# A change to a kernel

A Trainium2 kernel in Tile. Each change is traced through the code before it is run; then its result is given, and at the end why.

## The inputs

From the reference program:

~~~python
D_MODEL = 2048
BATCH = 1
SEQ = 512
DEPTH = 1
PLE_DIM = 256
HEAD_DIM = 128
ATTN_HEADS = 8
RET_HEADS = 8
ATTN_WIDTH = ATTN_HEADS * HEAD_DIM
RET_WIDTH = RET_HEADS * HEAD_DIM
MIX_WIDTH = ATTN_WIDTH + RET_WIDTH
IN_COLS = 3 * ATTN_WIDTH + 4 * RET_WIDTH
D_FF = -(-(8 * D_MODEL) // (3 * 256)) * 256
MOBA_BLOCK = 256
MOBA_TOPK = 3
MOBA_Q_CHUNK = 32
RET_CHUNK = 128
ROPE_THETA = 10000.0
RMS_EPS = 1e-6
NEG_INF = -1e30
kernel_name = "hymba_moba_retnet_hybrid_layer"
_drawn_inputs = setup_inputs
def setup_inputs(seed: int = 0) -> dict:
    key = jax.random.key(seed)
    ks = jax.random.split(key, 20)
    f32 = jnp.float32
    nrm = lambda k, shape, fan: jax.random.normal(k, shape, f32) * (fan ** -0.5)
    gain = lambda k, shape: 1.0 + 0.05 * jax.random.normal(k, shape, f32)
    return {
        "x": jax.random.normal(ks[0], (BATCH, SEQ, D_MODEL), f32),
        "p": jax.random.normal(ks[1], (DEPTH, BATCH, SEQ, PLE_DIM), f32),
        "g_mix": gain(ks[2], (DEPTH, D_MODEL)),
        "w_in": nrm(ks[3], (DEPTH, D_MODEL, IN_COLS), D_MODEL),
        "q_norm": gain(ks[4], (DEPTH, HEAD_DIM)),
        "k_norm": gain(ks[5], (DEPTH, HEAD_DIM)),
        "g_ret": gain(ks[6], (DEPTH, RET_WIDTH)),
        "w_o": nrm(ks[7], (DEPTH, MIX_WIDTH, D_MODEL), MIX_WIDTH),
        "g_ffn": gain(ks[8], (DEPTH, D_MODEL)),
        "w_gate": nrm(ks[9], (DEPTH, D_MODEL, D_FF), D_MODEL),
        "w_up": nrm(ks[10], (DEPTH, D_MODEL, D_FF), D_MODEL),
        "w_down": nrm(ks[11], (DEPTH, D_FF, D_MODEL), D_FF),
        "g_ple": gain(ks[12], (DEPTH, D_MODEL)),
        "w_ple_gate": nrm(ks[13], (DEPTH, D_MODEL, D_MODEL), D_MODEL),
        "b_ple_gate": 0.01 * jax.random.normal(ks[14], (DEPTH, D_MODEL), f32),
        "w_ple_proj": nrm(ks[15], (DEPTH, PLE_DIM, D_MODEL), PLE_DIM),
    }
def setup_inputs(seed=0):
    import zlib
    import numpy as np
    out = dict(_drawn_inputs(seed))
    spreads = {}
    factors = {'q_norm': 8.0, 'k_norm': 8.0, 'g_ret': 2.746, 'g_ple': 23.881, 'b_ple_gate': 200.0}
    for name, (base, spread) in spreads.items():
        noise = np.random.default_rng([zlib.crc32(name.encode()), seed]).standard_normal(out[name].shape)
        drawn = base * np.exp(spread * noise) if base else spread * noise
        out[name] = __import__('jax').numpy.asarray(drawn.astype(out[name].dtype))
    for name, factor in factors.items():
        out[name] = (out[name] * factor).astype(out[name].dtype)
    return out
~~~

## The kernel

This version passes the check below. Parts that the changes do not touch are left out, as marked.

~~~python
import math
from contextlib import ExitStack
import numpy as np
import concourse.bass as bass
import concourse.tile as tile
from concourse import mybir
from concourse._compat import with_exitstack
F32 = mybir.dt.float32
F32R = mybir.dt.float32r
BF16 = mybir.dt.bfloat16
AF = mybir.ActivationFunctionType
ALU = mybir.AluOpType
AX = mybir.AxisListType
P = 128
T = 512
D = 2048
NB = T // P
NC = D // P
NS = D // 512
HD = 128
NPAIR = 4
DFF = 5632
FS = DFF // 512
EPS = 1e-6
NEG = -1e30
SCALE = 1.0 / math.sqrt(HD)
@with_exitstack
def layer_kernel(ctx, tc, x, xT, pT, g_mix, wqk, w_vg, qk_norm, g_ret, w_ow, g_ffn,
# ... lines 29 to 31 left out
    PSUM = bass.MemoryType.PSUM
    def pool(name, bufs=1, side="left", **kw):
        return tc.tile_pool(name=name, bufs=bufs, side=side, reuse_waits="tile", **kw)
    consts = ctx.enter_context(tc.tile_pool(name="consts", bufs=1))
    stat = ctx.enter_context(tc.tile_pool(name="stat", bufs=4))
    rawq = ctx.enter_context(tc.tile_pool(name="rawq", bufs=4))
    wq = ctx.enter_context(tc.tile_pool(name="wq", bufs=3))
    tp_p = ctx.enter_context(tc.tile_pool(name="tp_p", bufs=2, space=PSUM))
    dram = ctx.enter_context(tc.tile_pool(name="dram", bufs=1, space=bass.MemoryType.DRAM))
    def split(H, L, src, scale=None):
        if scale is None:
            nc.scalar.activation(H, src, AF.Copy)
            nc.vector.tensor_tensor(L, src, H.bitcast(F32), op=ALU.subtract)
        else:
            nc.scalar.activation(H, src, AF.Copy, scale=scale)
            nc.vector.scalar_tensor_tensor(L, src, scale, H.bitcast(F32),
                                           op0=ALU.mult, op1=ALU.subtract)
    in_order = [False]
    def matmul(*args, **kw):
        ins = nc.tensor.matmul(*args, **kw)
        if in_order[0]:
            tc.keep_in_program_order(ins)
    def transpose(o, a):
        ins = nc.tensor.transpose(o, a, ident)
        if in_order[0]:
            tc.keep_in_program_order(ins)
    def mm3(o, aH, aL, bH, bL, start, stop, goes_on=False):
        matmul(o, aH, bH, start=start, stop=False, skip_group_check=goes_on)
        matmul(o, aH, bL, start=False, stop=False, skip_group_check=goes_on)
        matmul(o, aL, bH, start=False, stop=stop, skip_group_check=goes_on)
    def sub(o, a, b):
        nc.vector.tensor_tensor(o, a, b, op=ALU.subtract)
    def plus(o, a, b):
        nc.vector.tensor_tensor(o, a, b, op=ALU.add)
    def power(dst, src, n):
        nc.gpsimd.tensor_tensor(dst, src, neghalf[:, :1].to_broadcast([P, n]), op=ALU.pow)
    def rstd_of(ssq, r):
        nc.vector.tensor_reduce(r, ssq, axis=AX.X, op=ALU.add)
        nc.vector.tensor_scalar(r, r, 1.0 / D, EPS, op0=ALU.mult, op1=ALU.add)
        power(r, r, NB)
    def over_partitions(r):
        tp = tp_p.tile([P, T], F32, name="tp", tag="tp")
        for b in range(NB):
            transpose(tp[:, b * P:(b + 1) * P], r[:, b:b + 1].to_broadcast([P, P]))
        return tp
    ident = consts.tile([P, P], F32)
    neghalf = consts.tile([P, 1], F32)
    gm = consts.tile([P, NC], F32)
    gf = consts.tile([P, NC], F32)
    gp = consts.tile([P, NC], F32)
    gr = consts.tile([P, 8], F32)
    nc.vector.memset(neghalf, -0.5)
    nc.scalar.dma_start(gm, g_mix)
    ssq = [stat.tile([P, NB, NS], F32, name=f"ssq{i}", bufs=1) for i in range(3)]
    rstd = [stat.tile([P, NB], F32, name=f"rstd{i}", bufs=1) for i in range(3)]
    ORDER = ["1", "5", "6", "3", "7", "2", "4"]
    def kept(name, n):
        return {p: dram.tile([P, n + 2 if p == "4" and n == 4 else n, 2, 256], F32R, name=f"{name}_{p}")
                for p in ORDER}
    KG = [8, 8, 6]
# ... lines 92 to 95 left out
    xd = [[dram.tile([P, NS, T], F32, name=f"x{i}_{b}") for b in range(NB)] for i in range(4)]
    ppd = [dram.tile([P, NS, T], F32, name=f"pp_{b}") for b in range(NB)]
    vd = [dram.tile([P, NB, 2, 1024], F32R, name=f"v_{i}") for i in range(2)]
    sgd = dram.tile([P, NB, 1024], F32, name="sg")
    BANK = {"1": "X", "5": "Z", "6": "Y", "3": "Z", "7": "Y", "2": "X", "4": "Y"}
    OPENS = "1564"
    SOURCE = {"1": "11", "5": "11", "6": "11", "3": "22", "7": "12", "2": "21", "4": "11"}
    QUARTER = {"3": (0, 1), "7": (1, 1), "2": (0, 0), "4": (1, 0)}
# ... lines 104 to 106 left out
    pools = {}
    def later(n, fn):
        due.setdefault(now[0] + n, []).append(fn)
    def run(before=lambda i: None):
        i = -3
        while i < len(steps) or due:
            now[0] = i
            before(i)
            for n, act in ((2, "extract"), (3, "add"), (0, "multiply")):
                if 0 <= i + n < len(steps):
                    g, p, u = steps[i + n]
                    getattr(g, act)(p, u)
            for fn in due.pop(i, []):
                fn()
            i += 1
        steps.clear()
    def ev_tile(tag, bufs=2, shape=(P, T), name=None, dt=F32):
        return pools["ev"].tile(list(shape), dt, name=name or tag, tag=tag, bufs=bufs)
    def factors(a0, a1, sink):
        lo, hi = slice(0, 256), slice(256, 512)
        t = [ev_tile("t", 2, (P, 2, 256)) for _ in range(2)]
        s1, s2, s3, s4 = t[0][:, 0], t[0][:, 1], t[1][:, 0], t[1][:, 1]
        made = {"1": a0[:, lo], "5": s1, "6": s2, "3": s4, "7": s3, "2": a1[:, lo], "4": a1[:, hi]}
        first = {"5": lambda: sub(s1, a0[:, hi], a1[:, hi]), "6": lambda: sub(s2, a0[:, lo], s1),
                 "3": lambda: sub(s4, a1[:, lo], s2), "7": lambda: sub(s3, a1[:, hi], s2)}
        for p in ORDER:
            if p in first:
                first[p]()
            H, L, end = sink(p)
            split(H, L, made[p])
            end()
    def into(tiles, k):
        return lambda p: (tiles[p][:, k, 0, :], tiles[p][:, k, 1, :], lambda: None)
    def spill(where, k, wait=1):
        def sink(p):
            o = ev_tile("o", 4, (P, 2, 256), dt=F32R)
            store = lambda: nc.sync.dma_start(where[p][:, k].bitcast(F32), o.bitcast(F32))
            return o[:, 0, :], o[:, 1, :], lambda: later(wait, store) if wait else store()
        return sink
    def factor_tile(p):
        return pools.get("s" + p, pools["s"]).tile(
            [P, 8, 2, 256], F32R, name="s" + p, tag="s" + p)
    def reload(tiles, where, n, wait={}):
        def go(p):
            tiles[p] = factor_tile(p)
            nc.sync.dma_start(tiles[p][:, :n].bitcast(F32), where[p][:, :n].bitcast(F32))
            if n == 4 and p == "4":
                nc.sync.dma_start(tiles[p][:, 6:].bitcast(F32), where[p][:, 4:].bitcast(F32))
        return lambda p: later(wait[p], lambda: go(p)) if p in wait else go(p)
    class Group:
        def __init__(self, src, units, tiles, evac, order=None, after=lambda p: None, ready=lambda p, u: None):
            self.src, self.units, self.tiles, self.evac = src, units, tiles, evac
            self.after, self.ready = after, ready
            self.raw, self.bank, self.w, self.next = {}, {}, {}, None
            self.left = {p: len(units) for p in ORDER}
            steps.extend((self, p, u) for p, u in
                         (order or [(p, u) for p in ORDER for u in range(len(units))]))
        def load(self, q, u):
            t = rawq.tile([P, 2, T], F32, name="raw", tag={"11": "l1", "12": "bd"}.get(q, "c"))
            nc.sync.dma_start(t, self.src(int(q[0]) - 1, int(q[1]) - 1, self.units[u]))
            self.raw[q, u] = t
        def load_next(self, q, u):
            if self.next is not None:
                n, m = len(self.units), len(self.next.units)
                for v in [u] + (list(range(n, m)) if u == n - 1 else []):
                    if v < m:
                        self.next.load(q, v)
        def add(self, p, u):
            r = lambda q: self.raw[q, u]
            if p == "5":
                plus(r("11"), r("11"), r("12"))
            elif p == "6":
                plus(r("11"), r("11"), r("22"))
            elif p == "7":
                plus(r("12"), r("12"), r("22"))
                self.load("21", u)
            elif p == "4":
                plus(r("11"), r("11"), r("21"))
                self.load_next("22", u)
        def extract(self, p, u):
            wh = wq.tile([P, 2, T], F32R, name="wh", tag="wh")
            wl = wq.tile([P, 2, T], F32R, name="wl", tag="wl")
            split(wh, wl, self.raw[SOURCE[p], u])
            self.w[p, u] = wh, wl
            if p == "4":
                self.load_next("11", u)
            elif p == "7":
                self.load_next("12", u)
            self.ready(p, u)
        def multiply(self, p, u):
# ... lines 197 to 199 left out
            if first:
                self.bank[k] = [pools.get("chain" + k, pools["chain"]).tile([P, T], F32, name=k + str(b), tag=k + str(b))
# ... lines 202 to 213 left out
    def chained(groups):
        for a, b in zip(groups, groups[1:]):
            a.next = b
        for q in ("11", "12", "22"):
            for u in range(len(groups[0].units)):
                groups[0].load(q, u)
    def evacuate(finish, ahead=None):
        def evac(g, p):
            X, Y, Z = (g.bank.get(k) for k in "XYZ")
            quarter = QUARTER.get(p)
            early = [ahead(*quarter, b) if quarter and ahead else None for b in range(2)]
            def go():
                if p == "1":
                    g.e1 = [ev_tile("e1") for _ in range(2)]
                elif p == "5":
                    g.e5 = [ev_tile("e5") for _ in range(2)]
                elif p == "6":
                    g.v = [ev_tile("v") for _ in range(2)]
                for b in range(2):
                    if p == "1":
                        nc.scalar.activation(g.e1[b], X[b], AF.Copy)
                    elif p == "5":
                        nc.scalar.activation(g.e5[b], Z[b], AF.Copy)
                    elif p == "6":
                        sub(g.v[b], Y[b], g.e1[b])
                    elif p == "3":
                        plus(g.v[b], Z[b], g.v[b])
                        finish(*quarter, b, g.v[b], early[b])
                    elif p == "7":
                        sub(g.e1[b], Y[b], g.e1[b])
                        plus(g.e5[b], g.e5[b], g.e1[b])
                        finish(*quarter, b, g.e5[b], early[b])
                    elif p == "2":
                        finish(*quarter, b, X[b], early[b])
                    elif p == "4":
                        sub(g.e1[b], Y[b], g.e1[b])
                        finish(*quarter, b, g.e1[b], early[b])
            later(1 if p == "5" else 2, go)
        return evac
    def chunk_of(get, k):
        tp = tp_p.tile([P, T], F32, name="tp", tag="tp")
        for b in range(NB):
            transpose(tp[:, b * P:(b + 1) * P], get(b)[:, k * P:(k + 1) * P])
        return tp
    def to_factors(get, k0, sink, gain=None):
        tps = [chunk_of(get, k) for k in (k0, k0 + 1)]
        a1 = ev_tile("A")
        if gain is None:
            nc.scalar.activation(a1, tps[1], AF.Copy)
            factors(tps[0], a1, sink)
        else:
            a0 = ev_tile("A")
            nc.scalar.activation(a0, tps[0], AF.Copy, scale=gain(k0))
            nc.scalar.activation(a1, tps[1], AF.Copy, scale=gain(k0 + 1))
            factors(a0, a1, sink)
    def residual(n, i, units, old, new, turn):
        outs = {}
        def ahead(th, nh, b):
            t = ev_tile("g", 4, name="xin")
            nc.sync.dma_start(t, old(2 * th + b, 2 * n + nh))
            return t
        def finish(th, nh, b, part, t):
            tb = 2 * th + b
            s = 2 * n + nh
            o = t if (th, nh) == (0, 0) else part
            plus(o, part, t)
            later(1, lambda: nc.sync.dma_start(new(tb, s), o))
            if turn is None:
                return
            j, gain, where, tiles = turn
            sq = ev_tile("A", name="sq")
            nc.scalar.activation(sq, o, AF.Square, accum_out=ssq[j][:, tb, s:s + 1])
            outs[tb, nh] = o
            if len([k for k in outs if k[1] == nh]) < NB:
                return
            for u in range(2):
# ... lines 290 to 294 left out
                wait = 1 + 2 * u if n == 0 else units - 2 + u if nh else 1 + u
                later(wait, lambda u=u, sink=sink: to_factors(
                    lambda b: outs[b, nh], 2 * u, sink, lambda c: gain[:, 4 * s + c:4 * s + c + 1]))
            if n == 1 and nh == 0:
# ... lines 299 to 304 left out
    h = hp.tile([P, NC, 2, T], F32R, name="h", tag="h")
# ... lines 306 to 315 left out
    pools["chain"] = chain_ctx.enter_context(pool("chain", space=PSUM))
    zeros = ev_tile("o", 4, name="zeros", dt=BF16)
    nc.vector.memset(zeros, 0.0)
    warm = ev_tile("v", name="warm")
    nc.scalar.activation(warm[:, :P], zeros[:, :P], AF.Copy)
    idle = tp_p.tile([P, T], F32, name="tp", tag="tp")
    for _ in range(10):
        nc.tensor.matmul(idle, zeros[:, :P], zeros, start=True, stop=True)
    class Plain:
        def __init__(self):
            self.raw, self.w = {}, {}
            steps.extend((self, "q", u) for u in range(NC // 2))
        def load(self, u):
            self.raw[u] = rawq.tile([P, 2, T], F32, name="raw", tag="l1" if u < 4 else "c")
            nc.sync.dma_start(self.raw[u], wqk[0, u])
        def add(self, p, u):
            pass
        def extract(self, p, u):
            self.w[u] = [wq.tile([P, 2, T], F32R, name=n, tag=n) for n in ("wh", "wl")]
            split(*self.w[u], self.raw[u])
        def multiply(self, p, u):
            if u == 0:
                self.acc = [pools["chain"].tile([P, T], F32, name=k, tag=k) for k in ("Y0", "Y1", "Z0", "Z1")]
            wh, wl = self.w.pop(u)
            for b in range(NB):
                at = slice(b * P, (b + 1) * P)
                for c in range(2):
                    k = 2 * u + c
                    mm3(self.acc[b], h[:, k, 0, at], h[:, k, 1, at], wh[:, c, :], wl[:, c, :], k == 0, k == NC - 1)
            if u == NC // 2 - 1:
                later(1, self.evac)
        def evac(self):
            for b in range(NB):
                t = ev_tile("o", 4, name="z0")
                nc.scalar.activation(t, self.acc[b], AF.Copy)
                nc.sync.dma_start(zd[b], t)
    zd = [dram.tile([P, T], F32, name=f"z_{b}") for b in range(NB)]
    first = Plain()
    def h_chunk(k, tag="o", bufs=4):
        t = ev_tile(tag, bufs, name="x")
        nc.sync.dma_start(t, xT[k * P:(k + 1) * P, :])
        nc.scalar.activation(t, t, AF.Copy, scale=gm[:, k:k + 1])
        return t
    def first_factors(k):
        a = [h_chunk(2 * k + c, ("e1", "e5")[c], 2) for c in range(2)]
        lo, hi = slice(0, 256), slice(256, 512)
        t = [ev_tile("v", name="t", shape=(P, 2, 256)) for _ in range(2)]
        s1, s2, s3, s4 = t[0][:, 0], t[0][:, 1], t[1][:, 0], t[1][:, 1]
        sub(s1, a[0][:, hi], a[1][:, hi])
        sub(s2, a[0][:, lo], s1)
        split(s_h["5"][:, k, 0, :], s_h["5"][:, k, 1, :], s1)
        split(s_h["6"][:, k, 0, :], s_h["6"][:, k, 1, :], s2)
        sub(s4, a[1][:, lo], s2)
        sub(s3, a[1][:, hi], s2)
        split(s_h["3"][:, k, 0, :], s_h["3"][:, k, 1, :], s4)
        split(s_h["7"][:, k, 0, :], s_h["7"][:, k, 1, :], s3)
    def values(i):
        def finish(th, nh, b, part, _):
            tb = 2 * th + b
            H = ev_tile("o", 4, name="vH", dt=F32R)
            L = ev_tile("o", 4, name="vL", dt=F32R)
            split(H, L, part, rstd[0][:, tb:tb + 1])
            for k, t in enumerate((H, L)):
                later(1, lambda k=k, t=t: nc.sync.dma_start(
                    vd[i][:, tb, k, nh * T:(nh + 1) * T].bitcast(F32), t.bitcast(F32)))
        return evacuate(finish)
    def gates():
        def finish(th, nh, b, part, _):
            tb = 2 * th + b
            s = ev_tile("o", 4, name="sg") if (th, nh) == (0, 0) else part
            nc.scalar.activation(s, part, AF.Silu, scale=rstd[0][:, tb:tb + 1])
            later(1, lambda: nc.sync.dma_start(sgd[:, tb, nh * T:(nh + 1) * T], s))
        return evacuate(finish)
    kinds = [values(0), values(1), gates()]
# ... lines 390 to 392 left out
    nc.sync.dma_start(gf, g_ffn)
    nc.sync.dma_start(gp, g_ple)
    nc.sync.dma_start(gr, g_ret)
    def beside(i):
        if -2 <= i < NC // 2 - 2:
            for k in (2 * i + 4, 2 * i + 5):
                t = h_chunk(k)
                split(h[:, k, 0, :], h[:, k, 1, :], t)
            first.load(i + 2)
        if 4 <= i < 4 + NC // 2:
            first_factors(i - 4)
        for at, q in ((3, "11"), (6, "12"), (8, "22")):
            if at <= i < at + 4:
                groups[0].load(q, i - at)
        if 7 <= i < 23:
            b, s = divmod(i - 7, NS)
            t = ev_tile("o", 4, name="xn")
            nc.sync.dma_start(t, x[b * P:(b + 1) * P, s * T:(s + 1) * T])
            sq = ev_tile("o", 4, name="sq")
            nc.scalar.activation(sq, t, AF.Square, accum_out=ssq[0][:, b, s:s + 1])
        elif i == 23:
            rstd_of(ssq[0], rstd[0])
    run(beside)
    s_ctx.close()
    ev_ctx.close()
    chain_ctx.close()
    mix_ctx = ctx.enter_context(ExitStack())
    ap = mix_ctx.enter_context(pool("ap", side="right"))
    pools["ev"] = ev2 = mix_ctx.enter_context(pool("ev_mix", side="right"))
    acc_ctx = ctx.enter_context(ExitStack())
# ... lines 423 to 426 left out
    slot = [0]
    pieces = {}
    def at_slot(n, fn):
        pieces.setdefault(slot[0] + n, []).append(fn)
    def tick():
        slot[0] += 1
        for fn in pieces.pop(slot[0], []):
            fn()
    def rp_tile(name, shape=(P, T)):
        return ev2.tile(list(shape), F32, name=name, tag="rp", bufs=4)
    def rm_tile(name, shape=(P, T), dt=F32):
        return ev2.tile(list(shape), dt, name=name, tag="rm", bufs=4)
    hT = [(h[:, k, 0, :], h[:, k, 1, :]) for k in range(NC)]
    tags = ["l1", "bd", "c"]
    stream = [wqk[i, u] for i in range(1, 2 * NPAIR) for u in range(NC // 2)] + [pT] + [w_pp[n] for n in range(NS)]
    ready = []
    def weights():
        while stream and len(ready) < (3 if len(stream) > NS - 1 else 2):
            tags.append(tags.pop(0))
            raw = rawq.tile([P, 2, T], F32, name="raw", tag=tags[0])
            wh = wq.tile([P, 2, T], F32R, name="wh", tag="wh")
            wl = wq.tile([P, 2, T], F32R, name="wl", tag="wl")
            nc.sync.dma_start(raw, stream.pop(0))
            split(wh, wl, raw)
            ready.append((wh, wl))
        return ready.pop(0)
    def projection(rows):
        accs = [acc_p.tile([P, T], F32, name="acc", tag="acc") for _ in range(4)]
        for u in range(NC // 2):
            wh, wl = weights()
            for f in range(4):
                tick()
                at = slice(f * P, (f + 1) * P)
                for c in range(2):
                    k = 2 * u + c
                    H, L = hT[k]
                    if rows:
                        mm3(accs[f], H[:, at], L[:, at], wh[:, c, :], wl[:, c, :], k == 0, k == NC - 1)
                    else:
                        mm3(accs[f], wh[:, c, at], wl[:, c, at], H, L, k == 0, k == NC - 1)
        return accs
    sides = ap.tile([P, 3, P], F32, name="sides", tag="dec")
    mask, gain = sides[:, 0, :], sides[:, 1:, :]
    nc.sync.dma_start(mask, mask_c)
    nc.sync.dma_start(gain, bass.AP(tensor=qk_norm.tensor, offset=qk_norm.offset,
                                    ap=[[0, P], [HD, 2], [1, HD]]))
    nc.vector.tensor_scalar(gain[:, 0, :], gain[:, 0, :], SCALE, None, op0=ALU.mult)
    tab = []
    tabs = [ap.tile([P, 2, NB, HD], F32, name="rope", tag=tag) for tag in ("rope", "rope2")]
    cs, sn = rm_tile("cs", (P, NB, HD)), rm_tile("sn", (P, NB, HD))
    nc.sync.dma_start(cs, rope_c[:, 0])
    nc.sync.dma_start(sn, rope_c[:, 1])
    for s in range(2):
        nc.vector.tensor_tensor(tabs[0][:, s], cs, gain[:, s:s + 1, :].to_broadcast([P, NB, HD]), op=ALU.mult)
        for u in range(2):
            here, there = slice(u * 64, u * 64 + 64), slice(64 - u * 64, 128 - u * 64)
            nc.vector.tensor_tensor(tabs[1][:, s, :, here], sn[:, :, here],
                                    gain[:, s:s + 1, there].to_broadcast([P, NB, 64]), op=ALU.mult)
    rstd1 = rstd[0]
    rstd1sq = stat.tile([P, NB], F32, name="rstd1sq", bufs=1)
    nc.vector.tensor_tensor(rstd1sq, rstd1, rstd1, op=ALU.mult)
    def load_ropeT():
        t = ap.tile([P, 2, T], F32, name="ropeT", tag="rope")
        nc.sync.dma_start(t, ropeT_c)
        bc = rp_tile("bc")
        nc.scalar.activation(bc, over_partitions(rstd1), AF.Copy)
        nc.vector.tensor_tensor(t, t, bc[:, None, :].to_broadcast([P, 2, T]), op=ALU.mult)
        tab.append(t)
    def qk_pair():
        H = ap.tile([P, T], F32R, name="qkH", tag="qkH", bufs=4)
        L = ap.tile([P, T], F32R, name="qkL", tag="qkL", bufs=4)
        return H, L
    def v_of(i):
        v = ap.tile([P, NB, 2, 256], F32R, name="v", tag="v")
        j = i % NPAIR
        for b in range(NB):
            nc.sync.dma_start(v[:, b].bitcast(F32), vd[i // NPAIR][:, b, :, j * 256:(j + 1) * 256].bitcast(F32))
        return v
    def p_tiles():
        PH = ap.tile([P, 1664], F32R, name="PH", tag="PH")
        PL = ap.tile([P, 1664], F32R, name="PL", tag="PL")
        return PH, PL
    def weighted(v, ps, j):
        PH, PL = ps
        hd = slice(j * HD, (j + 1) * HD)
        o = at_p.tile([P, T], F32, name="at", tag="at")
        for kb in range(NB):
            q0 = min(kb, 2) * P
            at = slice(384 * kb + q0, 384 * kb + T)
            mm3(o[:, q0:], v[:, kb, 0, hd], v[:, kb, 1, hd], PH[:, at], PL[:, at], kb == 0, kb == NB - 1)
        return o
    def qk_attn(i):
        made, norms = [], []
        def evac(b, acc):
            z = rp_tile("z", (P, 2, 2, HD))
            m = rm_tile("m", (P, 2, 2, 2, HD // 2))
            a4 = acc.rearrange("p (s h d) -> p s h d", s=2, h=2)
            a5 = acc.rearrange("p (s h u e) -> p s h u e", s=2, h=2, u=2)
            cs, sn = tabs
            nc.vector.tensor_tensor(z, a4, cs[:, :, b, None, :].to_broadcast([P, 2, 2, HD]), op=ALU.mult)
            half = HD // 2
            for u in range(2):
                nc.vector.tensor_tensor(m[:, :, :, u], a5[:, :, :, 1 - u],
                                        sn[:, :, b, None, u * half:(u + 1) * half].to_broadcast([P, 2, 2, half]),
                                        op=ALU.mult)
            ms = stat.tile([P, 4], F32, name="ms")
            sq = rm_tile("sq")
            for j in range(4):
                nc.scalar.activation(sq[:, j * HD:(j + 1) * HD], acc[:, j * HD:(j + 1) * HD],
                                     AF.Square, accum_out=ms[:, j:j + 1])
            nc.vector.tensor_scalar(ms, ms, rstd1sq[:, b:b + 1], 1.0 / HD, op0=ALU.mult, op1=ALU.mult)
            nc.vector.tensor_scalar(ms, ms, EPS, None, op0=ALU.add)
            rs = stat.tile([P, 4], F32, name="rs", tag="rsqk", bufs=2 * NB)
            power(rs, ms, 4)
            nc.vector.tensor_scalar(rs, rs, rstd1[:, b:b + 1], None, op0=ALU.mult)
            plus(z, z, m.rearrange("p s h u e -> p s h (u e)"))
            z3 = z.rearrange("p s h d -> p (s h) d")
            for j in (2, 3):
                nc.scalar.activation(z3[:, j], z3[:, j], AF.Copy, scale=rs[:, j:j + 1])
            made.append(z)
            norms.append(rs)
        if i == 0:
            for b in range(NB):
                t = rm_tile("z0")
                nc.sync.dma_start(t, zd[b])
                evac(b, t)
        else:
            for b, acc in enumerate(projection(True)):
                evac(b, acc)
        return made, norms
    def attend(z, norms, v, j):
        got, pts, ps = [], {}, []
        def turned(s):
            tp = tp_p.tile([P, T], F32, name="tp", tag="tp")
            for b in range(NB):
                transpose(tp[:, b * P:(b + 1) * P], z[b][:, s, j, :])
            H, L = qk_pair()
            split(H, L, tp)
            got.extend([H, L])
        def scores(qb):
            qH, qL, kH, kL = got
            nk = (qb + 1) * P
            q = slice(qb * P, nk)
            n = max(nk, 256)
            s = at_p.tile([P, T], F32, name="at", tag="at")
            mm3(s[:, :n], qH[:, q], qL[:, q], kH[:, :n], kL[:, :n], True, True)
            nc.vector.tensor_tensor(s[:, q], s[:, q], mask, op=ALU.add)
            mx = stat.tile([P, 1], F32, name="mx")
            nc.vector.tensor_reduce(mx, s[:, :nk], axis=AX.X, op=ALU.max, negate=True)
            scale = norms[qb][:, j:j + 1]
            nc.vector.tensor_scalar(mx, mx, scale, None, op0=ALU.mult)
            pt = ap.tile([P, T], F32, name="pt", tag="pt", bufs=2)
            sm = stat.tile([P, 1], F32, name="sm")
            nc.scalar.activation(pt[:, :nk], s[:, :nk], AF.Exp, bias=mx, scale=scale, accum_out=sm)
            nc.vector.reciprocal(sm, sm)
            nc.vector.tensor_scalar(pt[:, :nk], pt[:, :nk], sm, None, op0=ALU.mult)
            pts[qb] = pt
        def weights_turned(qb):
            if not ps:
                ps.extend(p_tiles())
                for t in ps:
                    nc.vector.tensor_scalar(t[:, 1408:1536], ident, 0.0, None, op0=ALU.mult)
            PH, PL = ps
            nk = (qb + 1) * P
            tp = tp_p.tile([P, T], F32, name="tp", tag="tp")
            for kb in range(qb + 1):
                transpose(tp[:, kb * P:(kb + 1) * P], pts[qb][:, kb * P:(kb + 1) * P])
            blocks = lambda t: t.rearrange("p (k c) -> p k c", c=P)[:, qb:4 * qb + 1:3, :]
            split(blocks(PH), blocks(PL), tp[:, :nk].rearrange("p (k c) -> p k c", c=P))
        def result():
            o = weighted(v[0], ps, j)
            a = ev_tile("A", name="o")
            nc.scalar.activation(a, o, AF.Copy)
            return a
        return turned, scores, weights_turned, result
    def qk_ret(i):
        made = []
        def evac(f, acc):
            if f == 2:
                both = ap.tile([P, 2, T], F32, name="zr", tag="rope2")
                z, m = both[:, 0], both[:, 1]
            else:
                z, m = rm_tile("zr"), rm_tile("mr")
            nc.scalar.activation(z, acc, AF.Copy)
            half = HD // 2
            nc.scalar.dma_start(m[:half], z[half:])
            nc.scalar.dma_start(m[half:], z[:half])
            cs, sn = tab[0][:, 0, :], tab[0][:, 1, :]
            nc.vector.tensor_tensor(z, z, cs, op=ALU.mult)
            nc.vector.tensor_tensor(m, m, sn, op=ALU.mult)
            nc.vector.tensor_tensor(z, z, m, op=ALU.add)
            H, L = qk_pair()
            split(H, L, z)
            made.append((H, L))
        for f, acc in enumerate(projection(False)):
            evac(f, acc)
        return made
    def retain(qk, v, j, h):
        (qH, qL), (kH, kL) = qk[j], qk[2 + j]
        own = {}
        def load():
            own["dec"] = ap.tile([P, P + T], F32, name="dec", tag="dec")
            nc.sync.dma_start(own["dec"], decay_c[h])
            own["sg"] = rp_tile("sg", (P, NB, HD))
            nc.sync.dma_start(own["sg"], sgd[:, :, h * HD:(h + 1) * HD])
        def scores(kb):
            if kb == 0:
                own["p"] = p_tiles()
            PH, PL = own["p"]
            q0 = min(kb, 2) * P
            n = T - q0
            d0 = P - (kb * P - q0)
            s = at_p.tile([P, T], F32, name="at", tag="at")
            k = slice(kb * P, (kb + 1) * P)
            mm3(s[:, :n], kH[:, k], kL[:, k], qH[:, q0:], qL[:, q0:], True, True)
            pf = ap.tile([P, T], F32, name="pt", tag="pt", bufs=2)
            nc.vector.tensor_tensor(pf[:, :n], s[:, :n], own["dec"][:, d0:d0 + n], op=ALU.mult)
            at = slice(384 * kb + q0, 384 * kb + T)
            split(PH[:, at], PL[:, at], pf[:, :n])
        def normed(half):
            PH, PL = own["p"]
            if half == 0:
                own["r"] = rp_tile("r", (P, NB, HD))
                own["ms"] = stat.tile([P, NB], F32, name="ms")
                own["sq"] = ap.tile([P, T], F32, name="pt", tag="pt", bufs=2)
            r, ms, sq = own["r"], own["ms"], own["sq"]
            hd = slice(j * HD, (j + 1) * HD)
            o = at_p.tile([P, 2, 2, HD], F32, name="at", tag="at")
            for qb in (2 * half, 2 * half + 1):
                for kb in range(qb + 1):
                    at = slice(384 * kb + qb * P, 384 * kb + (qb + 1) * P)
                    matmul(o[:, qb % 2], PH[:, at], v[0][:, kb, :, hd], start=kb == 0, stop=False)
                    matmul(o[:, qb % 2], PL[:, at], v[0][:, kb, :, hd], start=False, stop=kb == qb)
            both = slice(2 * half, 2 * half + 2)
            nc.scalar.activation(r[:, both], o[:, :, 0], AF.Copy)
            plus(r[:, both], r[:, both], o[:, :, 1])
            for qb in (2 * half, 2 * half + 1):
                nc.scalar.activation(sq[:, qb * P:(qb + 1) * P], r[:, qb], AF.Square, accum_out=ms[:, qb:qb + 1])
            if half == 0:
                return
            nc.vector.tensor_scalar(ms, ms, 1.0 / HD, EPS, op0=ALU.mult, op1=ALU.add)
            rs = stat.tile([P, NB], F32, name="rs")
            power(rs, ms, NB)
            for qb in range(NB):
                nc.vector.scalar_tensor_tensor(r[:, qb], r[:, qb], rs[:, qb:qb + 1], own["sg"][:, qb],
                                               op0=ALU.mult, op1=ALU.mult)
        def result():
            tp = tp_p.tile([P, T], F32, name="tp", tag="tp")
            for qb in range(NB):
                transpose(tp[:, qb * P:(qb + 1) * P], own["r"][:, qb])
            a = ev_tile("A", name="r")
            nc.scalar.activation(a, tp, AF.Copy, scale=gr[:, h:h + 1])
            return a
        return load, scores, normed, result
    def back(p, pairs):
        return nc.sync.dma_start(s_o[p][:, pairs].bitcast(F32), s_mix[p][:, pairs].bitcast(F32))
    def paced(ins, by):
        tc.add_manual_dep(ins.ins, by.ins.name, mybir.DependencyInfo(mybir.DependencyClass.Sync, mybir.DependencyReason.DATA),
                          reason="paced")
    s_o = {}
    def mixed(i, made):
        spilled = spill(s_mix, i, 0)
        direct = into(s_o, i)
        factors(*made, lambda p: (direct if p in s_o else spilled)(p))
    def heads(i, made):
        out, v, plan = [], [], []
        def put(fn, *at):
            plan.extend((n, lambda k=k: fn(k)) for k, n in enumerate(at))
        at_slot(8, lambda: v.append(v_of(i)))
        if i < NPAIR:
            for j, (turns, steps_s, steps_w, last) in enumerate(((11, (14, 15, 18, 19), (18, 19, 22, 23), 26),
                                                                 (20, (24, 25, 28, 29), (28, 29, 32, 33), 38))):
                turned, scores, weights_turned, result = attend(*made, v, j)
                put(turned, turns, turns + 1)
                put(weights_turned, *steps_w)
                put(scores, *steps_s)
                plan.append((last, lambda result=result: out.append(result())))
            if i == 0:
                plan = [(n + 3, fn) for n, fn in plan]
        else:
            for j, (at, steps_s, steps_n, last) in enumerate(((8, (11, 12, 13, 14), (17, 18), 24),
                                                              (16, (19, 20, 21, 22), (25, 26), 31))):
                load, scores, normed, result = retain(made, v, j, 2 * (i - NPAIR) + j)
                plan.append((at, load))
                put(scores, *steps_s)
                put(normed, *steps_n)
                plan.append((last, lambda result=result: out.append(result())))
        for n, fn in plan:
            at_slot(n, fn)
        at_slot(plan[-1][0], lambda: mixed(i, out))
    for i in range(2 * NPAIR):
        if i == NPAIR:
            load_ropeT()
        qk = qk_attn(i) if i < NPAIR else qk_ret(i)
        heads(i, qk)
    h_ctx.close()
    pools["s"] = ctx.enter_context(pool("s2"))
    s_o.update({p: factor_tile(p) for p in "1563"})
    pTH, pTL = weights()
    for n in range(NS):
        wh, wl = weights()
        accs = [acc_p.tile([P, T], F32, name="acc", tag="acc") for _ in range(NB)]
        for b in range(NB):
            tick()
            at = slice(b * P, (b + 1) * P)
            for c in range(2):
                mm3(accs[b], pTH[:, c, at], pTL[:, c, at], wh[:, c, :], wl[:, c, :], c == 0, c == 1)
            t = (rm_tile if n else rp_tile)("pp")
            copied = nc.scalar.activation(t, accs[b], AF.Copy)
            nc.sync.dma_start(ppd[b][:, n], t)
        for p in "156":
            paced(back(p, slice(2 * n, 2 * n + 2 if n < 3 else 7)), copied)
    paced(back("3", slice(0, 7)), copied)
    acc_ctx.close()
    pools["chain"] = ctx.enter_context(pool("chain2", space=PSUM))
    def take_over(i):
        if 0 <= i < 8:
            tick()
            tick()
        if i == 5:
            at_ctx.close()
            pools["chainY"] = ctx.enter_context(pool("chain3", space=PSUM, side="right"))
        if i == 8:
            assert not pieces
            in_order[0] = False
            mix_ctx.close()
            later_s = ctx.enter_context(pool("s3"))
            pools.update({"s" + p: later_s for p in "724"})
            pools["ev"] = ctx.enter_context(pool("ev3", side="right"))
            s_o.update({p: factor_tile(p) for p in "724"})
            for p in "724":
                nc.sync.dma_start(s_o[p].bitcast(F32), s_mix[p].bitcast(F32))
    s_c, s_e = {}, {}
    s_d = [{}, {}, {}]
    turning = {"1": 4, "5": 1}
    groups = []
    for n in range(2):
        groups.append(Group(lambda kh, nh, u, n=n: w_ow[n, kh, nh, u], range(4), s_o,
                            residual(n, 0, 4, lambda tb, s: x[tb * P:(tb + 1) * P, s * T:(s + 1) * T],
                                     lambda tb, s: xd[0][tb][:, s], (1, gf, s_h2, s_c)),
                            None if n else in_units(((0, 1, 2), (3,))),
                            reload(s_c, s_h2, 4, turning) if n else lambda p: None))
    def swiglu(j):
        kg = min(j // 4, 2)
        act = {}
        def finish(th, nh, b, part, _):
# ... lines 773 to 776 left out
            r = rstd[1][:, tb:tb + 1]
            s = ev_tile("g", 4) if th == 0 else part
            nc.scalar.activation(s, part, AF.Silu, scale=r)
            a = act[tb]
            nc.vector.scalar_tensor_tensor(a, a, r, s, op0=ALU.mult, op1=ALU.mult)
            if tb == 3:
                for u in range(2):
                    sink = spill(s_a[kg], 2 * (j - 4 * kg) + u)
                    later(1 + 2 * u, lambda u=u, sink=sink: to_factors(lambda b: act[b], 2 * u, sink))
        return evacuate(finish)
    for j in range(FS):
        groups.append(Group(lambda kh, nh, u, j=j: w_gu[j, kh, nh, u], range(4), s_c, swiglu(j),
                            None if j else in_units(((0, 1), (3,), (2,))),
                            reload(s_d[0], s_a[0], KG[0]) if j == FS - 1 else lambda p: None))
    first = [0, 4, 8, 11]
    for kg in range(3):
        for n in range(2):
            after = lambda p: None
            if n == 1:
                after = reload(s_d[kg + 1], s_a[kg + 1], KG[kg + 1]) if kg < 2 else reload(s_e, s_h3, 4, turning)
            groups.append(Group(lambda kh, nh, u, n=n: w_dn[n, kh, nh, u], range(first[kg], first[kg + 1]), s_d[kg],
                                residual(n, kg, first[kg + 1] - first[kg], lambda tb, s, kg=kg: xd[kg][tb][:, s],
                                         lambda tb, s, kg=kg: xd[kg + 1][tb][:, s],
                                         (2, gp, s_h3, s_e) if kg == 2 else None), None, after))
    bias_t = []
    def load_bias():
        for s in range(NS):
            t = ev_tile("o", 4, name="bias")
            nc.sync.dma_start(t, bass.AP(tensor=b_pg.tensor, offset=b_pg.offset + s * T, ap=[[0, P], [1, T]]))
            bias_t.append(t)
    def gate(n):
        def ahead(th, nh, b):
            tb, s = 2 * th + b, 2 * n + nh
            t = [ev_tile("g", 4, name="xin"), ev_tile("g", 4, name="pp")]
            nc.sync.dma_start(t[0], xd[3][tb][:, s])
            nc.sync.dma_start(t[1], ppd[tb][:, s])
            return t
        def finish(th, nh, b, part, t):
            tb, s = 2 * th + b, 2 * n + nh
            o = ev_tile("A", name="y") if (th, nh) == (0, 0) else part
            nc.vector.scalar_tensor_tensor(o, part, rstd[2][:, tb:tb + 1], bias_t[s], op0=ALU.mult, op1=ALU.add)
            nc.scalar.activation(o, o, AF.Sigmoid)
            nc.vector.tensor_tensor(o, o, t[1], op=ALU.mult)
            plus(o, o, t[0])
            nc.sync.dma_start(out[tb * P:(tb + 1) * P, s * T:(s + 1) * T], o)
        return evacuate(finish, ahead)
    for n in range(2):
        groups.append(Group(lambda kh, nh, u, n=n: w_pl[n, kh, nh, u], range(4), s_e, gate(n),
                            None if n else in_units(((0, 1), (3,), (2,)))))
    chained(groups)
    b_at = steps.index((groups[-2], "3", 0))
    def before(i):
        take_over(i)
        if i == b_at:
            load_bias()
    run(before)
def _constants():
    pos = np.arange(T, dtype=np.float32)
    inv_a = np.power(np.float32(10000.0), -np.arange(0, HD, 2, dtype=np.float32) / np.float32(HD))
    inv_r = np.power(np.float32(10000.0), -np.linspace(0.0, 1.0, HD // 2, dtype=np.float32))
    rope = []
    for inv in (inv_a, inv_r):
# ... lines 839 to 850 left out
def _units(w):
    K, N = w.shape
    return np.ascontiguousarray(w.reshape(K // 256, 2, P, N // 512, 512).transpose(3, 0, 2, 1, 4))
def _quarters(w):
    K, N = w.shape
    return np.ascontiguousarray(w.reshape(K // 512, 2, 2, P, N // 1024, 2, 512).transpose(4, 2, 5, 0, 3, 1, 6))
def _layout(x, p, g_mix, w_in, q_norm, k_norm, g_ret, w_o, g_ffn, w_gate, w_up,
            w_down, g_ple, w_ple_gate, b_ple_gate, w_ple_proj):
    c = np.ascontiguousarray
    W = w_in[0]
# ... lines 861 to 876 left out
def kernel(**inputs):
# ... lines 878 to 882 left out
    for name, a in arrays.items():
        feeds[f"in_{name}"] = a
        args[name] = nc.dram_tensor(f"in_{name}", a.shape, mybir.dt.from_np(a.dtype), kind="ExternalInput").ap()
    o = nc.dram_tensor("out_0", (T, D), F32, kind="ExternalOutput").ap()
# ... lines 887 to 891 left out
~~~

## The check

Each version is built for the chip and then run in the instruction-level simulator with its race detector on. The run must end, and the outputs must be finite and agree with the reference within bounds. A version can fail by a data race, a semaphore race, a deadlock, NaN or inf, wrong values, a read of memory that it has not written, or a refusal by the build. The simulator fills memory that was never written with NaN and refuses most reads of bytes that still belong to an earlier tile. Tile gives a tile its slot at its first write; tiles of one tag take their slots in the order in which the code first writes them, while other ready work may be reordered; a deadlock over slots is found when the kernel is built. The race detector takes semaphore waits and drains, with what follows from them, as order. Queue order serves between TensorE's matmuls and transposes, except in the row-tile case below; on another engine it does not order a compute instruction's write after an earlier compute instruction's read, whatever the distance. It also counts as data races, when nothing orders them, two engines on one PSUM bank and 32-partition quadrant, reads included; two matmuls from different row tiles of one tiling mode into one bank and quadrant; and two Pool instructions in which different Q7 cores both read or both write the same 16 partitions, the cores being counted from each operand's start partition. A wait on an engine's compute instruction covers its earlier compute instructions. Most reads of SBUF or PSUM bytes last written under another tensor's name are refused, padding included.

## Change 1, to the kernel above

~~~diff
--- before.py
+++ after.py
@@ -349,7 +349,13 @@
                 t = ev_tile("o", 4, name="z0")
                 nc.scalar.activation(t, self.acc[b], AF.Copy)
                 nc.sync.dma_start(zd[b], t)
+                later(1 + b // 2, lambda b=b, t=t: squares(ms0[b], t, self.acc[b]))
     zd = [dram.tile([P, T], F32, name=f"z_{b}") for b in range(NB)]
+    ms0 = [stat.tile([P, 4], F32, name="ms0", bufs=NB) for _ in range(NB)]
+    def squares(ms, junk, of):
+        for j in range(4):
+            nc.scalar.activation(junk[:, j * HD:(j + 1) * HD], of[:, j * HD:(j + 1) * HD],
+                                 AF.Square, accum_out=ms[:, j:j + 1])
     first = Plain()
     def h_chunk(k, tag="o", bufs=4):
         t = ev_tile(tag, bufs, name="x")
@@ -399,18 +405,18 @@
                 t = h_chunk(k)
                 split(h[:, k, 0, :], h[:, k, 1, :], t)
             first.load(i + 2)
-        if 4 <= i < 4 + NC // 2:
-            first_factors(i - 4)
-        for at, q in ((3, "11"), (6, "12"), (8, "22")):
+        if 7 <= i < 7 + NC // 2:
+            first_factors(i - 7)
+        for at, q in ((3, "11"), (7, "12"), (11, "22")):
             if at <= i < at + 4:
                 groups[0].load(q, i - at)
-        if 7 <= i < 23:
-            b, s = divmod(i - 7, NS)
+        if 9 <= i < 25:
+            b, s = divmod(i - 9, NS)
             t = ev_tile("o", 4, name="xn")
             nc.sync.dma_start(t, x[b * P:(b + 1) * P, s * T:(s + 1) * T])
             sq = ev_tile("o", 4, name="sq")
             nc.scalar.activation(sq, t, AF.Square, accum_out=ssq[0][:, b, s:s + 1])
-        elif i == 23:
+        elif i == 25:
             rstd_of(ssq[0], rstd[0])
     run(beside)
     s_ctx.close()
@@ -473,7 +479,10 @@
     nc.vector.tensor_scalar(gain[:, 0, :], gain[:, 0, :], SCALE, None, op0=ALU.mult)
     tab = []
     tabs = [ap.tile([P, 2, NB, HD], F32, name="rope", tag=tag) for tag in ("rope", "rope2")]
-    cs, sn = rm_tile("cs", (P, NB, HD)), rm_tile("sn", (P, NB, HD))
+    cs, sn = (ap.tile([P, NB, HD], F32, name=n, tag="pt", bufs=2) for n in ("cs", "sn"))
+    z0 = ap.tile([P, NB, 2, 256], F32R, name="z0", tag="v")
+    for b in range(NB):
+        nc.sync.dma_start(z0[:, b].rearrange("p c e -> p (c e)").bitcast(F32), zd[b])
     nc.sync.dma_start(cs, rope_c[:, 0])
     nc.sync.dma_start(sn, rope_c[:, 1])
     for s in range(2):
@@ -485,6 +494,9 @@
     rstd1 = rstd[0]
     rstd1sq = stat.tile([P, NB], F32, name="rstd1sq", bufs=1)
     nc.vector.tensor_tensor(rstd1sq, rstd1, rstd1, op=ALU.mult)
+    eps1 = stat.tile([P, NB], F32, name="eps1", bufs=1)
+    nc.vector.reciprocal(eps1, rstd1sq)
+    nc.vector.tensor_scalar(eps1, eps1, EPS, None, op0=ALU.mult)
     def load_ropeT():
         t = ap.tile([P, 2, T], F32, name="ropeT", tag="rope")
         nc.sync.dma_start(t, ropeT_c)
@@ -517,7 +529,7 @@
         return o
     def qk_attn(i):
         made, norms = [], []
-        def evac(b, acc):
+        def evac(b, acc, ms=None):
             z = rp_tile("z", (P, 2, 2, HD))
             m = rm_tile("m", (P, 2, 2, 2, HD // 2))
             a4 = acc.rearrange("p (s h d) -> p s h d", s=2, h=2)
@@ -529,17 +541,13 @@
                 nc.vector.tensor_tensor(m[:, :, :, u], a5[:, :, :, 1 - u],
                                         sn[:, :, b, None, u * half:(u + 1) * half].to_broadcast([P, 2, 2, half]),
                                         op=ALU.mult)
-            ms = stat.tile([P, 4], F32, name="ms")
-            sq = rm_tile("sq")
-            for j in range(4):
-                nc.scalar.activation(sq[:, j * HD:(j + 1) * HD], acc[:, j * HD:(j + 1) * HD],
-                                     AF.Square, accum_out=ms[:, j:j + 1])
-            nc.vector.tensor_scalar(ms, ms, rstd1sq[:, b:b + 1], 1.0 / HD, op0=ALU.mult, op1=ALU.mult)
-            nc.vector.tensor_scalar(ms, ms, EPS, None, op0=ALU.add)
+            if ms is None:
+                ms = stat.tile([P, 4], F32, name="ms")
+                squares(ms, rm_tile("sq"), acc)
+            plus(z, z, m.rearrange("p s h u e -> p s h (u e)"))
+            nc.vector.tensor_scalar(ms, ms, 1.0 / HD, eps1[:, b:b + 1], op0=ALU.mult, op1=ALU.add)
             rs = stat.tile([P, 4], F32, name="rs", tag="rsqk", bufs=2 * NB)
             power(rs, ms, 4)
-            nc.vector.tensor_scalar(rs, rs, rstd1[:, b:b + 1], None, op0=ALU.mult)
-            plus(z, z, m.rearrange("p s h u e -> p s h (u e)"))
             z3 = z.rearrange("p s h d -> p (s h) d")
             for j in (2, 3):
                 nc.scalar.activation(z3[:, j], z3[:, j], AF.Copy, scale=rs[:, j:j + 1])
@@ -547,9 +555,7 @@
             norms.append(rs)
         if i == 0:
             for b in range(NB):
-                t = rm_tile("z0")
-                nc.sync.dma_start(t, zd[b])
-                evac(b, t)
+                evac(b, z0[:, b].rearrange("p c e -> p (c e)").bitcast(F32), ms0[b])
         else:
             for b, acc in enumerate(projection(True)):
                 evac(b, acc)
@@ -606,7 +612,7 @@
                 both = ap.tile([P, 2, T], F32, name="zr", tag="rope2")
                 z, m = both[:, 0], both[:, 1]
             else:
-                z, m = rm_tile("zr"), rm_tile("mr")
+                z, m = [rm_tile(n) for n in ("zr", "mr")]
             nc.scalar.activation(z, acc, AF.Copy)
             half = HD // 2
             nc.scalar.dma_start(m[:half], z[half:])
@@ -692,10 +698,10 @@
         out, v, plan = [], [], []
         def put(fn, *at):
             plan.extend((n, lambda k=k: fn(k)) for k, n in enumerate(at))
-        at_slot(8, lambda: v.append(v_of(i)))
+        at_slot(17 if i <= NPAIR else 8, lambda: v.append(v_of(i)))
         if i < NPAIR:
-            for j, (turns, steps_s, steps_w, last) in enumerate(((11, (14, 15, 18, 19), (18, 19, 22, 23), 26),
-                                                                 (20, (24, 25, 28, 29), (28, 29, 32, 33), 38))):
+            for j, (turns, steps_s, steps_w, last) in enumerate(((12, (15, 16, 19, 20), (19, 20, 23, 24), 27),
+                                                                 (21, (25, 26, 39, 40), (29, 30, 42, 43), 46))):
                 turned, scores, weights_turned, result = attend(*made, v, j)
                 put(turned, turns, turns + 1)
                 put(weights_turned, *steps_w)
@@ -705,15 +711,17 @@
                 plan = [(n + 3, fn) for n, fn in plan]
         else:
             for j, (at, steps_s, steps_n, last) in enumerate(((8, (11, 12, 13, 14), (17, 18), 24),
-                                                              (16, (19, 20, 21, 22), (25, 26), 31))):
+                                                              (18, (19, 20, 21, 22), (25, 26), 31))):
                 load, scores, normed, result = retain(made, v, j, 2 * (i - NPAIR) + j)
-                plan.append((at, load))
                 put(scores, *steps_s)
                 put(normed, *steps_n)
+                plan.append((at, load))
                 plan.append((last, lambda result=result: out.append(result())))
+            if i == NPAIR:
+                plan = [(n + 6, fn) for n, fn in plan]
         for n, fn in plan:
             at_slot(n, fn)
-        at_slot(plan[-1][0], lambda: mixed(i, out))
+        at_slot(plan[-1][0] + (2 if i < NPAIR else 9 if i < 2 * NPAIR - 1 else 0), lambda: mixed(i, out))
     for i in range(2 * NPAIR):
         if i == NPAIR:
             load_ropeT()
@@ -731,9 +739,12 @@
             at = slice(b * P, (b + 1) * P)
             for c in range(2):
                 mm3(accs[b], pTH[:, c, at], pTL[:, c, at], wh[:, c, :], wl[:, c, :], c == 0, c == 1)
-            t = (rm_tile if n else rp_tile)("pp")
+            if n:
+                t = rm_tile("pp")
+            else:
+                t = rp_tile("pp") if b > 1 else ap.tile([P, T], F32, name="pp", tag="pt", bufs=2)
             copied = nc.scalar.activation(t, accs[b], AF.Copy)
-            nc.sync.dma_start(ppd[b][:, n], t)
+            nc.gpsimd.dma_start(ppd[b][:, n], t)
         for p in "156":
             paced(back(p, slice(2 * n, 2 * n + 2 if n < 3 else 7)), copied)
     paced(back("3", slice(0, 7)), copied)
~~~

### Trace

1. Hunks in order.
   - `Plain.evac` queues `squares(ms0[b], t, self.acc[b])` on tag `o`, banks Y0/Y1/Z0/Z1 and a new `ms0` (stat, 4 bufs).
   - `beside` moves `first_factors`, the "12" and "22" loads of `groups[0]` and the `xn` squares later.
   - `cs`, `sn` move to tag `pt`. A new `z0` sits in tag `v`.
   - `eps1` is a new [P, NB] stat tile.
   - `evac` of `qk_attn` takes `ms`, uses `eps1` and drops the last multiply by `rstd1`.
   - `qk_ret` builds z and m by a list, with the same calls.
   - `heads` changes the slots of `v_of`, the attention pieces, the retention loads and `mixed`.
   - The `pp` staging uses tag `pt` for two tiles of n = 0, and the store moves to `nc.gpsimd`.

2. `Plain.evac`. The last `multiply` is at i = 7, so `evac` runs at i = 8 and `squares` at i = 9 (b 0, 1) and i = 10 (b 2, 3). Can `xn` at i = 9 deadlock, since `before(9)` is written ahead of `squares`? The four z0 tiles hold the four `o` slots, so `xn` waits for their release. `squares` needs only `t`, `acc[b]` and `ms0[b]`, none of which waits for `xn`. The rewrite of `t` after its store to `zd[b]` is a tracked dependency on one tile. The suspicion closes.

3. `ms0`: each of the four tiles has its own buffer, and `squares` writes columns 0..3 before `qk_attn(0)` reads them. `junk` and `of` are both fp32; ScalarE may read PSUM and write SBUF.

4. `beside` counts. `first_factors` runs for k = i - 7, so i = 7..14 gives k = 0..7. `xn` runs for i = 9..24, which is 16 (b, s) pairs. `rstd_of` runs at i = 25, after the last square. All indices are covered.

5. Algebra. The old value is (ms·r²/HD + EPS)^-0.5 · r. The new one is (ms/HD + EPS/r²)^-0.5, which is equal. `eps1[:, b:b+1]` is a [P, 1] fp32 scalar operand beside an immediate, which VectorE accepts according to the Trainium skill's page on VectorE.

6. `z0` in tag `v`. Its shape [P, NB, 2, 256] is 512 fp32 per b, written by DMA from `zd[b]` and read by the four `evac` calls. `v_of(0)` comes at slot 17, later in the code. The bitcast views stay on the same tile. It closes.

7. Slot bases. `projection` ticks 8 x 4 = 32 times, and `qk_attn(0)` does not tick. So `heads(i)` is called at slot 32i: 0, 32, ..., 192 (i = 6), 224 (i = 7). The `pp` loop ticks 16 times (225..240), and `take_over` 16 times (241..256).

8. Tag `v`. For i = 0 the last `result` is at 46 + 3 = 49, and `v_of(1)` is at 32 + 17 = 49. `heads(0)` filed its piece first, so the read precedes the reload. For i = 3 the result is at 142 and `v_of(4)` at 145. It closes.

9. Tag `pt`, two slots. In j = 1, scores run at 25, 26, 39, 40 and turns of the weights at 29, 30, 42, 43. The next i starts at 47, and for i = 0 the last turn is at 46. At shared slots such as 19, `weights_turned` is filed before `scores`. It closes.

10. `qkH`/`qkL`, 4 slots. Could the evacuation of `qk_ret(4)` at slot 128 deadlock, as `heads(3)` still has scores at 135 and 136? Pairs f = 0, 1 take the two freed j = 0 slots. Pairs f = 2, 3 wait for those scores. The scores come during `projection(5)`, which needs the accumulators; these are released by `activation(z, acc)`, not by the splits. z and m for f = 3 reuse the slots of f = 0, whose splits can finish. The first use of the new pairs is at 128 + 17 = 145. It closes.

11. `dec` and `mask`. The mask is last read at 136, and the first retention load is at 128 + 14 = 142. The j = 1 load for i = 4 is at 152, after the j = 0 scores ending at 148. It closes.

12. `mixed`. The new line is `plan[-1][0] + (2 if i < NPAIR else 9 if i < 2 * NPAIR - 1 else 0)`. For i = 0 it fires at 51, for i = 3 at 144, for i = 4 at 128 + 37 + 9 = 174, for i = 5 at 200. For i = 7 it is 224 + 31 = 255, within 256, so the assertion holds. For i = 6 it is 192 + 31 + 9 = 232. Before the change it was 223.

13. Does 232 for i = 6 still fall before `s_o.update({p: factor_tile(p) for p in "1563"})`? That line runs once the eight `heads` calls are done, at slot 224. Slot 232 is the last tick of n = 1 in the `pp` loop, so `s_o` already holds 1, 5, 6, 3.

14. The sink is `(direct if p in s_o else spilled)(p)`. At slot 232, products 1, 5, 6 and 3 of pair 6 go directly into `s_o[p][:, 6]`; only 7, 2 and 4 go to `s_mix`. Formerly at 223 all seven went to `s_mix`, and only pair 7 used the direct way.

15. Who then writes `s_mix[p][:, 6]` for p in "1563"? The only writer shown is `spill(s_mix, i, 0)` with i = 6, whose store is not called for those products. Pairs 0..5 spill at their slots up to 200, and pair 7 goes directly. Nobody writes those bytes.

16. Who reads them? At n = 3, `back(p, slice(2 * n, 2 * n + 2 if n < 3 else 7))` copies pair slice 6:7 for "156", and `back("3", slice(0, 7))` copies 0..6. Both read `s_mix[p][:, 6]`, never written, and overwrite the correct values that `mixed(6)` had put in `s_o[p][:, 6]`. Pacing by `copied` alters only when, not what. This is the failure: unwritten DRAM, filled with NaN, is read and would feed the first `w_ow` group. The left-out lines near `kept` allocate these tiles; nothing printed fills them.

17. `pp` staging. Each `pt` tile for b = 0, 1 is written by `activation` before its store. A plain fp32 DMA from `nc.gpsimd` to DRAM is legal. The retention `pt` uses of `heads(7)` start at 235, later in the code than the n = 0 tiles (225 to 228). It closes.

18. Weighing. The riskier timing moves in steps 8 to 11 close on slot arithmetic. The fault of steps 13 to 16 follows from tick counts alone and holds on every schedule. The forecast is a read of never-written `s_mix` bytes by `back`.

Verdict before the run: it reads memory that it has not written, or goes out of bounds (chance of passing: 4 in 100).

### Result

The version deadlocked.

~~~text
DeadlockException: Deadlock detected!
Tile raw_1052 (needed by I-1053, InstDMACopy from kernel.py::166) is waiting for a slot of tag 'bd' of pool 'rawq' (bufs=4); all of that tag's slots are held by raw_527, raw_577, raw_629, raw_680.
Tile raw_1237 (needed by I-1238, InstDMACopy from kernel.py::166) is waiting for a slot of tag 'l1' of pool 'rawq' (bufs=4); all of that tag's slots are held by raw_363, raw_405, raw_447, raw_477.
Tile x_846 (needed by I-847, InstDMACopy from kernel.py::362) is waiting for a slot of tag 'e1' of pool 'ev' (bufs=2); all of that tag's slots are held by e1_842, e1_843.
Tile wh_981 (needed by I-983, InstActivation from kernel.py::43) is waiting for a slot of tag 'wh' (without tag= or offset=, a tile's tag is its name) of pool 'wq' (bufs=3); all of that tag's slots are held by wh_825, wh_941, wh_961.
Tile raw_1055 (needed by I-1056, InstDMACopy from kernel.py::166) is waiting for a slot of tag 'c' of pool 'rawq' (bufs=4); all of that tag's slots are held by raw_1026, raw_774, raw_819, raw_866.
If the tiles on a line above must be live at the same time, raise bufs= for their tag or give some of them another tag.
  line 898, in kernel: with tile.TileContext(nc, schedule_with_timeline_sim=True) as tc:
~~~

## Trying a fix

`x_846` is an `h_chunk` tile wanting an `e1` slot; both are held by `e1_842` and `e1_843`, the `g.e1` pair. `Plain` takes steps 0 to 7, so with the default order (likely; `groups[0]` is built in left-out lines) product 1 ends at step 11 and `later(2, go)` writes `g.e1` at i = 13. The moved `first_factors` asks for k = 7 at i = 14. `g.e1` lives until product 4, which waits behind product 5, which needs factor 7: a circle. The `wh` and `rawq` lines follow from it. The last call must come no later than `before(13)`, yet k = 7 must precede step 15, so starting at 6 suffices. Steps 13 to 16 also hold: pair 6 must spill before slot 224, so its `mixed` delay goes too.

~~~diff
--- before.py
+++ after.py
@@ -406,6 +406,6 @@
                 split(h[:, k, 0, :], h[:, k, 1, :], t)
             first.load(i + 2)
-        if 7 <= i < 7 + NC // 2:
-            first_factors(i - 7)
+        if 6 <= i < 6 + NC // 2:
+            first_factors(i - 6)
         for at, q in ((3, "11"), (7, "12"), (11, "22")):
             if at <= i < at + 4:
@@ -722,5 +722,5 @@
         for n, fn in plan:
             at_slot(n, fn)
-        at_slot(plan[-1][0] + (2 if i < NPAIR else 9 if i < 2 * NPAIR - 1 else 0), lambda: mixed(i, out))
+        at_slot(plan[-1][0] + (2 if i < NPAIR else 9 if i < 2 * NPAIR - 2 else 0), lambda: mixed(i, out))
     for i in range(2 * NPAIR):
         if i == NPAIR:
~~~

The last `x` tile in `e1` is now written in `before(13)`, ahead of `go` in the same iteration, and its readers need no later matmul, so `g.e1` gets its slots. Calls for i = 6 to 13 still cover k = 0 to 7. Pair 6 is spilled at slot 223, before `s_o` gains its tiles and before `back` copies it. No tile or byte is added. The remaining risk is a slot circle in the attention part that the first deadlock hid. Chance of passing: 85 in 100.

The patched version passed the check.

The pass confirms that the `e1` circle is gone; it was not run on a chip. The patch cures it and gives up one trip of the delay of `first_factors`. Pair 6's `mixed` goes back from slot 232 to 223; no run tested that hunk alone. "pair 6 must spill before slot 224" is too strong: slot 224 still precedes `s_o.update`, and keeping pair 6 out of `back` would also do. The product order rests on left-out lines, as the try said, and so does the reading of factor 7 by product 5, since the lines of `multiply` that read the factors are not printed.

## Why change 1 failed

Slots of one tag go in the code's order of first writes, a rule stated with the check. So a tile whose release depends on a call's output may not stand ahead of that call's own tiles while it and its like fill the tag. In the passing kernel the calls of `first_factors` ended at 11, two trips before the evacuation of product "1"; the patched version ends them at 13, still ahead of it.

On a chip. The build stops while the instructions are being ordered, so no program exists and nothing reaches a chip.

The trace in hindsight. Step 4 went wrong. It found that "i = 7..14 gives k = 0..7" and closed with "All indices are covered", checking coverage but not the tags. It never asked who else takes `e1` and `e5`, though the printed `evacuate` takes two `e1` tiles and `h_chunk` in `first_factors` names the same tag.

Step 2 asked about a deadlock only for tag `o`.

Steps 12 to 16, on `s_mix[p][:, 6]`, hold on recount, but no run shows that fault: the build of the failing version stopped first, and the patched version spills pair 6 before `s_o` is filled. Step 18 therefore ranked a later fault first.

To carry over. When a change delays calls in a software pipeline, list every other taker of each pool tag they use. Where tiles that can be released only through a delayed call's output fill all the slots of such a tag, check that the call still takes its own slots before them.
